# A change to a kernel

A Trainium2 kernel in raw Bass. Each change is traced through the code before it is run; then its result is given, and at the end why.

## The inputs

From the reference program:

~~~python
D_MODEL = 1024
BATCH = 1
SEQ = 1024
DEPTH = 2
CTX_LEN = 256
GRID_W = 64
N_EVEN = (DEPTH + 1) // 2
N_ODD = DEPTH // 2
EPS = 1e-6
M_HEADS = 4
M_HEAD_DIM = D_MODEL // M_HEADS
M_WIDTH = M_HEADS * M_HEAD_DIM
M_CHUNK = 128
M_CONV = 3
P_WINDOWS = (2, 4, 8, 16)
P_GROUPS = len(P_WINDOWS)
P_GROUP_DIM = D_MODEL // P_GROUPS
P_WIDTH = P_GROUPS * P_GROUP_DIM
AB_WIDTH = M_WIDTH + P_WIDTH
N_GATE = 4 * M_HEADS
GATE_OFF = 5 * M_WIDTH + 2 * P_WIDTH
AB_IN = GATE_OFF + N_GATE
A_HEADS = 16
A_KV_HEADS = 4
A_GROUP = A_HEADS // A_KV_HEADS
A_HEAD_DIM = D_MODEL // A_HEADS
A_WIDTH = A_HEADS * A_HEAD_DIM
A_KV_WIDTH = A_KV_HEADS * A_HEAD_DIM
A_WINDOW = 128
A_BLOCK = 128
A_BAND = A_BLOCK + 2 * A_WINDOW
ROPE_BASE = 10000.0
C_IN = 2 * A_WIDTH + 2 * A_KV_WIDTH
f32 = jnp.float32
DEPTH_2 = 1
CHUNK = 64
PLE_DIM = 256
ROPE_THETA = 10000.0
NORM_EPS = 1e-6
GLA_HEADS = 4
GLA_WIDTH = D_MODEL // 2
GLA_DK = GLA_WIDTH // 2 // GLA_HEADS
GLA_DV = GLA_WIDTH // GLA_HEADS
def setup_inputs(seed=0):
    out = dict(first_inputs(seed))
    for name, value in second_inputs(seed + 1).items():
        if name != "x":
            out[name + "_2"] = value
    return out
def setup_inputs(seed=0):
    import zlib
    import numpy as np
    out = dict(_drawn_inputs(seed))
    spreads = {}
    factors = {'g_pre': 2.936,
     'g_post': 4.55,
     'ab_mnorm': 23.19,
     'ab_pool_scale': 8.0,
     'c_sink': 64.0,
     'b_a_2': 3.185,
     'lam_q2_2': 8.0,
     'lam_k2_2': 8.0,
     'norm_ple_2': 3.161,
     'w_a_up_2': 3.201,
     'gla_norm_2': 2.67}
    for name, (base, spread) in spreads.items():
        noise = np.random.default_rng([zlib.crc32(name.encode()), seed]).standard_normal(out[name].shape)
        drawn = base * np.exp(spread * noise) if base else spread * noise
        out[name] = __import__('jax').numpy.asarray(drawn.astype(out[name].dtype))
    for name, factor in factors.items():
        out[name] = (out[name] * factor).astype(out[name].dtype)
    return out
~~~

## The kernel

This version passes the check below. Parts that the changes do not touch are left out, as marked.

~~~python
import math
from contextlib import ExitStack
from dataclasses import dataclass
import numpy as np
import concourse.bass as bass
from concourse import mybir
ALU = mybir.AluOpType
ACT = mybir.ActivationFunctionType
AX = mybir.AxisListType
F32 = mybir.dt.float32
F32R = mybir.dt.float32r
I32 = mybir.dt.int32
P = 128
D = 1024
KT = D // P
T, C = 1024, 256
R = T + C
XT, NT = T // P, R // P
H, DH = 4, 256
AH, AKV, AD = 16, 4, 64
FF = 2816
EPS = 1e-6
NEG = -1e30
# ... lines 24 to 34 left out
        self.eng, self.sem, self.n = eng, sem, n
# ... lines 36 to 41 left out
    def link(self, ins):
        self(ins)
        self.wait()
# ... lines 45 to 50 left out
    def item(self, phase, key, half=False):
# ... lines 52 to 121 left out
        for half in range(2):
# ... lines 123 to 154 left out
class Kern:
    def __init__(self, nc, ins, out, ctx):
# ... lines 157 to 170 left out
        self.one = self.sb(ctx, "one", [P, 1])
# ... lines 172 to 186 left out
        self.out_stored = [ctx.enter_context(nc.semaphore(f"out_stored{s}")) for s in range(2)]
# ... lines 188 to 197 left out
    def sb(self, st, name, shape, dt=F32):
        self.tiles += 1
        tile = st.enter_context(self.nc.sbuf_tensor(f"{name}_{self.tiles}", shape, dt))
        self.offset[name] = self.nc.sbuf_base - 4 * math.prod(shape[1:])
        return tile
# ... lines 203 to 205 left out
    def sem(self, name):
        s = self.nc.alloc_semaphore(name)
        self.phase_sems.append(s)
        return s
# ... lines 210 to 216 left out
        g, at, _ = VECS[name]
# ... lines 218 to 253 left out
        at = {"gqk": 0, "gv": 512, "gg": 1024, "dq": 1552, "dk": 2064, "dv": 2576}
# ... lines 255 to 266 left out
    def load_item(self, sp, n=None):
# ... lines 268 to 289 left out
    def load_phase(self, sp, phase, ahead=3):
# ... lines 291 to 298 left out
    def half(self, key, hi, rounded=True):
        at = HALF if hi else 0
        return (self.Wr if rounded else self.W)[:, self.pl.items[key] % 3, at:at + HALF]
    def split_hi(self, a, key, n=0, of=1):
        at = slice(n * (HALF // of), (n + 1) * (HALF // of))
        if n == 0:
            self.use_item(a, key)
        ins = a.activation(self.half(key, True)[:, at], self.half(key, False, False)[:, at], ACT.Copy)
# ... lines 307 to 309 left out
        at = slice(n * (HALF // of), (n + 1) * (HALF // of))
        if n == 0:
            v.wait_ge(self.w_hi, self.pl.halves[key] + 1)
        ins = v.tensor_tensor(self.half(key, False)[:, at], self.half(key, False, False)[:, at],
                              self.half(key, True)[:, at].bitcast(F32), ALU.subtract)
# ... lines 315 to 336 left out
    def pe_mod_sums(self, pe, wv, MB, done):
# ... lines 338 to 341 left out
        ins.then_inc(done, 1)
    def pe_mod_turn(self, pe, rows, MT, done):
        for t in range(4):
            ins = pe.matmul(MT[:, 2 * t:2 * t + 2], rows[:, t * P:(t + 1) * P], self.sel[:, :], start=True, stop=True)
        ins.then_inc(done, 1)
# ... lines 347 to 358 left out
    ch.link(a.activation(out, ss, ACT.Ln, bias=K.eps[:, :], scale=1.0 / width))
    return a.activation(out, out, ACT.Exp, scale=-0.5)
class Rows:
    def __init__(self, K, st, name, n, gated=False, has_y=True, store=None, n_store=0, depth=2, split=False, shifted=True, spare=None, low=None):
        self.shifted, self.low, self.HL = shifted, low, K.HL
        self.K, self.n, self.gated, self.has_y = K, n, gated, has_y
# ... lines 365 to 367 left out
        self.sq = K.sb(st, name + "_sq", [P, D])[:, :] if spare is None else spare[:, :, P:2 * P]
# ... lines 369 to 404 left out
        ch.link(a.activation(self.sq, bank, ACT.Square, accum_out=self.ss[:, 0, r:r + 1]))
# ... lines 406 to 414 left out
        ch.link(a.activation(self.sq, x, ACT.Square, accum_out=self.ss[:, 2, r:r + 1]))
        rstd(a, ch, self.K, self.ss[:, 3, r:r + 1], self.ss[:, 2, r:r + 1], D).then_inc(self.x_rs, 1)
    def vec_add(self, v, ch, r, key, bank, gg=None):
        K = self.K
# ... lines 419 to 451 left out
    def vec_value(self, v, r, tr, mul, add):
# ... lines 453 to 458 left out
        if self.shifted:
            v.wait_ge(self.ht_done, r + 1)
            v.tensor_tensor(h, h, add.unsqueeze(2).to_broadcast([P, KT, P]), ALU.add).then_inc(self.ht_val, 1)
# ... lines 462 to 465 left out
        at = slice(r * P, (r + 1) * P)
# ... lines 467 to 477 left out
def phase_start(K):
# ... lines 479 to 481 left out
    K.gg_d = K.dram("gg_rows", [3, D])
    K.hl_stack = ExitStack()
    K.HL = K.sb(K.hl_stack, "HT_lo", [P, KT, R], F32R)
    K.pt = K.sb(K.hl_stack, "p_turned", [P, 2, NT, P])
# ... lines 486 to 488 left out
    with ExitStack() as st:
# ... lines 490 to 501 left out
        sq = hv[:, 3, 0:D]
# ... lines 503 to 633 left out
        def _(a):
# ... lines 635 to 642 left out
            a.activation(sil[:, 0, :], K.col("c", 0, 16), ACT.Exp, scale=-1.0).then_inc(s_sil, 1)
# ... lines 644 to 674 left out
        def _(v):
# ... lines 676 to 682 left out
            def scale(q):
# ... lines 684 to 786 left out
    K.g_d = K.dram("g_rows", [2, H, R])
    K.w_d = K.dram("w_rows", [2, H, R])
    K.dec_d = K.dram("decays", [2, H, NT])
def mlstm_part(K, st):
    nc, i, HL = K.nc, K.i, K.HL
    K.y_d = K.dram("y_turned", [P, 16, R])
    order = [[8, 9] + list(range(8)), [9, 8] + list(range(7, -1, -1))]
    S = 2 * NT
# ... lines 795 to 805 left out
    Q = 68
    TURN_AFTER = 4
    slot = [0, 1, 2, 3, 0, 1, 4, 2, 3, 0]
    before = {4: 0, 5: 1, 7: 2, 8: 3, 9: 4}
# ... lines 810 to 823 left out
    sm = K.sb(st, "gate_small", [Q, 4, NT])
# ... lines 825 to 841 left out
    s_in, s_set = K.sem("ml_const_in"), K.sem("ml_set")
# ... lines 843 to 857 left out
    def sync(sp):
        sp.dma_start(mask[:, :, :], mask_d).then_inc(s_in, 16)
        K.load_phase(sp, "mlstm")
    def gpsimd(g):
# ... lines 862 to 871 left out
        for d in range(2):
            g.dma_start(K.w_d[d], carry[64 * d:64 * d + H, :]).then_inc(s_row, 16)
            g.dma_start(K.dec_d[d], sm[64 * d:64 * d + H, 3, :]).then_inc(s_row, 16)
        g.wait_ge(s_row, 96)
        g.dma_start(dec[:, :, :, :], K.dec_d.rearrange("(a d) h c -> a d h c", a=1)
                    .to_broadcast([P, 2, H, NT])).then_inc(s_dec, 16)
        for h in range(H):
            g.wait_ge(s_conv, 4 * h + 4)
            for d in range(2):
                g.dma_start(raw[:, d, 0:R], K.g_d[d, h:h + 1, :].to_broadcast([P, R])).then_inc(s_gr, 16)
            g.wait_ge(s_pt, 2 * h + 2)
            for d in range(2):
                g.dma_start(wr[:, d, :], K.w_d[d, h:h + 1, :].to_broadcast([P, R])).then_inc(s_wr, 16)
# ... lines 885 to 899 left out
    def copy_turned_y(a, h, n):
# ... lines 901 to 903 left out
        for m in range(2):
            ins = a.activation(yt[:, m, c * P:(c + 1) * P], X[:, xi % 2, m * P:(m + 1) * P], ACT.Copy,
                               scale=K.col("ab_mnorm", 2 * h + m))
# ... lines 907 to 1016 left out
    def scalar(a):
        ch = Chain(a, K.a_chain, K.an)
        def weigh_v(h, s):
# ... lines 1020 to 1023 left out
            a.activation(vw[:, d, :], V[:, c, :], ACT.Copy, scale=K.colg[:, 1, d, c, h:h + 1]).then_inc(s_vw, 1)
        def oz_gates(h, n):
# ... lines 1026 to 1030 left out
            if n == 6:
                a.wait_ge(s_num, h * S + 12)
# ... lines 1033 to 1035 left out
            a.activation(e, e, ACT.Exp, scale=-1.0).then_inc(s_oz, 1)
# ... lines 1037 to 1057 left out
        ch.link(a.activation(lf, lf, ACT.Exp, scale=-1.0))
        a.activation(lf, lf, ACT.Ln, bias=K.one[:, :]).then_inc(s_e, 1)
        for h in range(H):
# ... lines 1061 to 1066 left out
            if h == 0:
# ... lines 1068 to 1071 left out
                a.activation(sm[:, 3, :], sm[:, 3, :], ACT.Exp).then_inc(s_x, 1)
# ... lines 1073 to 1109 left out
        K.an = ch.n
    def vector(v):
        ch = Chain(v, K.v_chain, K.vn)
# ... lines 1113 to 1139 left out
        def weigh_q(h, s):
            d, j, c = steps[s]
            if h * S + s >= 4:
                v.wait_ge(s_num, h * S + s - 1)
# ... lines 1144 to 1146 left out
        def finish(h, s):
# ... lines 1148 to 1167 left out
            else:
                v.wait_ge(s_h, h * S + first_visit[c] + 1)
# ... lines 1170 to 1177 left out
        def o_gate(h, n):
            x = hh[:, row[final[n]], :]
            v.wait_ge(s_h, h * S + second_visit[final[n]] + 1)
# ... lines 1181 to 1189 left out
        def gate_scans():
# ... lines 1191 to 1227 left out
            v.tensor_tensor(sm[:, 3, :], sm[:, 1, :], sm[:, 2, :], ALU.subtract).then_inc(s_q, 1)
# ... lines 1229 to 1238 left out
        for h in range(H):
# ... lines 1240 to 1247 left out
            if h == 0:
                gate_cols(2)
                v.memset(V[:, :, DH:DH + 1], 1.0).then_inc(s_set, 1)
                v.wait_ge(s_in, 16)
# ... lines 1252 to 1288 left out
        K.vn = ch.n
# ... lines 1290 to 1299 left out
    def taken(pe, n):
        if n == 0:
            for r in (NT - 2, NT - 1):
                K.wait_read(pe, ("oz", H - 1, r))
        if n == 2:
            pe.wait_ge(s_h, H * S)
# ... lines 1306 to 1310 left out
def in1_part(K, st, rows):
    nc, HL = K.nc, K.HL
    K.q_stack, K.kv_stack = ExitStack(), ExitStack()
    K.QT = K.sb(K.q_stack, "QT", [P, 8, T])
    K.QTr = nc.alloc_sbuf_tensor_at("QT_rounded", [P, 8, T], F32R, offset=K.offset["QT"])
    K.KT = K.sb(K.kv_stack, "KT", [P, 2, R])
    K.V = K.sb(K.kv_stack, "V", [P, NT, 256])
    K.z_d = K.dram("z_turned", [XT, P, 8, P])
# ... lines 1319 to 1338 left out
    s_in, s_qr, s_tq, s_tqr = K.sem("a1_in"), K.sem("a1_rows_ready"), K.sem("a1_turned"), K.sem("a1_turned_read")
# ... lines 1340 to 1355 left out
    def taken(eng):
        for key in gates[-4:]:
            K.wait_read(eng, key)
    def sync(sp):
        rows.left(sp)
        sp.dma_start(cs[:, :, :, :], rot_d.rearrange("(r p) a n -> p r a n", p=P)).then_inc(s_in, 16)
# ... lines 1362 to 1396 left out
        for n, (stage, pair) in enumerate(pairs):
# ... lines 1398 to 1418 left out
    def scalar(a):
        ch = Chain(a, K.a_chain, K.an)
        rows.stored(a)
        for n, (stage, pair) in enumerate(pairs):
            if n in hi_before:
                K.split_hi(a, items[hi_before[n]])
            for m, key in enumerate(pair):
                j = 2 * n + m
                if stage[0] == "az":
# ... lines 1428 to 1435 left out
                    a.activation(e, e, ACT.Exp, scale=-1.0).then_inc(s_ez, 1)
# ... lines 1437 to 1450 left out
        K.an = ch.n
    def vector(v):
        ch = Chain(v, K.v_chain, K.vn)
# ... lines 1454 to 1465 left out
        v.wait_ge(s_in, 16)
        for n, (stage, pair) in enumerate(pairs):
# ... lines 1468 to 1505 left out
        K.vn = ch.n
    return Part(sync, gpsimd, tensor, scalar, vector, turned, (), read, stored, taken, left)
def attend_part(K, st, prev):
    nc, i = K.nc, K.i
    q, s = np.arange(P)[:, None], np.arange(P)[None, :]
    before = np.where(s >= q, 0.0, NEG)
    after = np.where(s <= q, 0.0, NEG)
# ... lines 1513 to 1519 left out
    K.ZT = nc.alloc_sbuf_tensor_at("z_turned_sb", [P, 8, T], F32, offset=ZT_AT)
    K.ZTr = nc.alloc_sbuf_tensor_at("o_turned_lo", [P, 8, T], F32R, offset=ZT_AT)
    msk = K.sb(st, "win_masks", [P, 3, 640])
    room = K.HT[:, :, :].rearrange("p k t -> p (k t)")
    pb = room[:, 0:8 * 644].rearrange("p (j n) -> p j n", n=644)
# ... lines 1525 to 1528 left out
    sm = K.sb(st, "sums", [P, 32])
    PS = K.ps(st, "PS", [P, 8 * 512])
    mk_d = nc.inline_tensor(mk, name="win_masks_d").ap()
    s_in, s_set, s_sk = K.sem("at_in"), K.sem("at_neg_sink"), K.sem("at_sink_put")
    s_z = [K.sem(f"at_z_in{n}") for n in range(XT)]
    s_s = [K.sem(f"at_scores{b}") for b in range(2)]
    s_nm, s_p, s_w = K.sem("at_max"), K.sem("at_probs"), K.sem("at_weights")
# ... lines 1536 to 1540 left out
        bi, p = divmod(u, 8)
        return bi, p, int(bi in (0, XT - 1))
# ... lines 1543 to 1547 left out
        bi, p, c0 = where(u)
        at = scores_at(u, b) + c0
# ... lines 1550 to 1560 left out
    def sync(sp):
        prev.turn(sp)
        sp.dma_start(msk[:, :, :], mk_d).then_inc(s_in, 16)
        sp.dma_start(sraw[:, :], i["c_sink"].to_broadcast([P, AH])).then_inc(s_in, 16)
        prev.left(sp)
        prev.done(sp)
        for bi in range(XT):
# ... lines 1568 to 1570 left out
    def gpsimd(g):
        g.wait_ge(s_set, 1)
        prev.left(g)
        for u in range(NU):
            hd = att_head(where(u)[1], 0)
            if u >= 4:
                g.wait_ge(s_p, 2 * u - 6)
            g.tensor_copy(pb[:, 2 * (u % 4):2 * (u % 4) + 2, 640], sink[:, hd:hd + 5:4]).then_inc(s_sk, 1)
    def tensor(pe):
        def scores(u):
            bi, p, c0 = where(u)
            if u >= 1:
                pe.wait_ge(s_nm, 2 * u)
# ... lines 1584 to 1626 left out
    def scalar(a):
        ch = Chain(a, K.a_chain, K.an)
# ... lines 1629 to 1636 left out
        for u in range(NU + 5):
# ... lines 1638 to 1641 left out
            if u < NU:
                c0 = where(u)[2]
                a.wait_ge(s_sk, u + 1)
                for b in range(2):
# ... lines 1646 to 1648 left out
                    a.wait_ge(s_nm, j + 1)
                    a.activation(probs(u, b)[:, c0 * P:641], probs(u, b)[:, c0 * P:641], ACT.Exp, scale=-1.0,
                                 bias=nm[:, j % 32:j % 32 + 1], accum_out=sm[:, j % 32:j % 32 + 1])\
                        .then_inc(s_p, 1)
# ... lines 1653 to 1657 left out
        K.an = ch.n
    def biggest(v, u, b):
        bi, p, c0 = where(u)
# ... lines 1661 to 1666 left out
        at = scores_at(u, b)
        v.tensor_tensor_reduce(probs(u, b)[:, c0 * P:640], PS[:, blk(at + c0, 5 - c0)], msk[:, which, c0 * P:640],
                               -0.125, sink[:, hd:hd + 1], ALU.add, ALU.min, nm[:, j % 32:j % 32 + 1])\
            .then_inc(s_nm, 1)
    def first_scores(v):
        v.wait_ge(s_in, 32)
# ... lines 1673 to 1676 left out
    K.first_scores = first_scores
    def vector(v):
        ch = Chain(v, K.v_chain, K.vn)
        def weights(u):
            c0 = where(u)[2]
            j = 2 * u % 32
            v.wait_ge(s_p, 2 * u + 2)
# ... lines 1684 to 1711 left out
        K.vn = ch.n
# ... lines 1713 to 1719 left out
    K.x_d = K.dram("x_rows", [T, D])
# ... lines 1721 to 1772 left out
    K.HL = K.ZTr
# ... lines 1774 to 1779 left out
def pool_part(K, st, prev):
# ... lines 1781 to 1790 left out
    rc = K.sb(st, "recip_counts", [P, 2, PADW])
# ... lines 1792 to 1802 left out
    s_in, s_clear, s_df = K.sem("pl_in"), K.sem("pl_clear"), K.sem("pl_df_ready")
# ... lines 1804 to 1812 left out
    def sync(sp):
        prev.done(sp)
        sp.dma_start(pw[:, :, :, :], i["ab_pool_w"][0].rearrange("g (k p) n -> p g k n", p=P)).then_inc(s_in, 16)
        K.load_phase(sp, "pool", 1)
    def gpsimd(g):
        def counts(gi):
            g.dma_start(rc[:, gi % 2, :], rc_d[gi:gi + 1, :].to_broadcast([P, PADW])).then_inc(s_rc[gi % 2], 16)
# ... lines 1820 to 1836 left out
    def tensor(pe):
# ... lines 1838 to 1878 left out
        for gi in range(4):
# ... lines 1880 to 1893 left out
            if gi == 0:
                pe.wait_ge(s_in, 16)
# ... lines 1896 to 1899 left out
    def scalar(a):
        ch = Chain(a, K.a_chain, K.an)
# ... lines 1902 to 1904 left out
        for gi in range(4):
            for ct in range(4):
# ... lines 1907 to 1914 left out
                for rc_, (c0, p0, n) in enumerate(CHUNKS):
# ... lines 1916 to 1931 left out
                    a.activation(e, e, ACT.Exp, scale=-1.0).then_inc(s_ez, 1)
        K.split_hi(a, ("out0", 0, 1))
        K.an = ch.n
    def vector(v):
        ch = Chain(v, K.v_chain, K.vn)
# ... lines 1937 to 2029 left out
        K.vn = ch.n
    def gated(eng):
        eng.wait_ge(s_df, 8)
    def done(eng):
        eng.wait_ge(s_yd, 128)
        eng.wait_ge(K.s_ggd[1], 16)
    def left(eng):
        K.wait_unit(eng, ("p", 3, 3, 2))
    def taken(pe, r):
        if r == 0:
            pe.wait_ge(s_modc, 8)
            return
        for m, rc_ in ((0, 2), (1, 0), (1, 1), (1, 2)):
            key = ("pm", 3, m, rc_)
            if K.pl.units[key] % 4 // 2 == r - 1:
                K.wait_read(pe, key)
        if r == 2:
            pe.wait_ge(s_ggr, 2)
# ... lines 2048 to 2053 left out
def rows_part(K, st, name, key, groups, turned, source, n_store, gg_rows=None, stream=None, ready=None, raw=None, raw_at=0,
# ... lines 2055 to 2093 left out
        K.freed_by[item] = (s_item, (per - 1) * g + kk + 1) if kk < per - 1 else (s_row, groups[g][-1] + 1)
# ... lines 2095 to 2176 left out
    K.early = (early_act, early_vec)
    def scalar(a):
        ch = Chain(a, K.a_chain, K.an)
# ... lines 2180 to 2215 left out
        K.an = ch.n
    def vector(v):
        ch = Chain(v, K.v_chain, K.vn)
# ... lines 2219 to 2269 left out
        K.vn = ch.n
# ... lines 2271 to 2278 left out
    def done(eng):
        eng.wait_ge(B.ht_lo, nr)
        eng.wait_ge(B.stored, 16 * n_store)
    def taken(pe, r):
        pe.wait_ge(s_free if gated else B.x_new, r + 1)
# ... lines 2284 to 2291 left out
    K.HL = K.nc.alloc_sbuf_tensor_at("HT_lo_1", [P, KT, R], F32R, offset=SBUF_TOP - 4 * KT * R)
# ... lines 2293 to 2299 left out
def mix_part(K, st, rows):
    nc, i = K.nc, K.i
    K.z_stack, K.diff_stack = ExitStack(), ExitStack()
    K.KT = K.sb(K.diff_stack, "dKT", [P, 4, T])
    K.V = K.sb(K.diff_stack, "dV", [P, XT, 512])
    K.Zg = K.sb(K.z_stack, "Zg", [P, XT, 512])
    K.QT = K.sb(K.z_stack, "dQT", [P, 4, T])
# ... lines 2307 to 2316 left out
    S = K.HT[:, 2:5, T:R]
    Sd = K.HT[:, 5, T:R]
    gn = K.HT[:, 6:8, T:R]
# ... lines 2320 to 2340 left out
    sq = K.sb(st, "gla_sq", [P, P])
# ... lines 2342 to 2356 left out
    s_in, s_wga, s_pos, s_item = K.sem("mx_in"), K.sem("mx_low_in"), K.sem("mx_pos_in"), K.sem("mx_item_done")
# ... lines 2358 to 2366 left out
        K.freed_by[(stage, 0)] = (s_item, n + 1)
# ... lines 2368 to 2392 left out
    def sync(sp):
# ... lines 2394 to 2397 left out
        for j in range(4):
            sp.dma_start(wup[32 * j:32 * j + 16, :], i["w_a_up_2"][0]).then_inc(s_in, 16)
        sp.dma_start(gn, i["gla_norm_2"].rearrange("a (k n) -> a k n", n=256).to_broadcast([P, 2, 256])).then_inc(s_in, 16)
        sp.dma_start(mk[:, :, :], mk_d).then_inc(s_in, 16)
# ... lines 2402 to 2404 left out
        sp.dma_start(ivr[:, :], inv_d.to_broadcast([P, 32])).then_inc(s_pos, 16)
        K.load_phase(sp, "mix")
    HL = K.HL
    def tensor(pe):
# ... lines 2409 to 2435 left out
        def up():
            pe.wait_ge(s_in, 96)
# ... lines 2438 to 2488 left out
        for n, (stage, pair) in enumerate(pairs):
# ... lines 2490 to 2521 left out
    def scalar(a):
        ch = Chain(a, K.a_chain, K.an)
        rows.done(a)
        for n, (stage, pair) in enumerate(pairs):
# ... lines 2526 to 2529 left out
            for m, key in enumerate(pair):
# ... lines 2531 to 2545 left out
                elif stage == "dv":
                    K.free_bank(a.activation(K.V[:, key[1], :], bank(key), ACT.Copy), key)
                else:
                    z = K.Zg[:, key[1], :]
# ... lines 2550 to 2552 left out
                    ch.link(a.activation(z, z, ACT.Exp, bias=K.cut[:, :], scale=-1.0))
                    ch.link(a.activation(z, z, ACT.Ln, bias=K.one[:, :]))
                    a.activation(z, z, ACT.Exp, scale=-1.0).then_inc(s_sg, 1)
# ... lines 2556 to 2559 left out
            if n == 3:
# ... lines 2561 to 2567 left out
                ch.link(a.activation(e[:, :, :], e[:, :, :], ACT.Exp, scale=-1.0))
                a.activation(e[:, :, :], e[:, :, :], ACT.Ln, bias=K.one[:, :]).then_inc(s_ln, 1)
            if n == 5:
                a.wait_ge(s_b, 2)
                a.activation(gdec[:, :, :], bs[:, :, 63::64], ACT.Exp, scale=1 / 16).then_inc(s_x, 1)
                a.activation(e[:, :, :], bs[:, :, :], ACT.Exp, scale=1 / 16).then_inc(s_e, 1)
            if n == 6:
                a.wait_ge(s_use, 1)
                a.activation(e[:, :, :], bs[:, :, :], ACT.Exp, scale=-1 / 16).then_inc(s_e, 1)
            if n == 13:
                a.preload_act_table_set("trig_and_small")
                a.activation(sn[:, 0, :, :], ang[:, :, :], ACT.Sin).then_inc(s_sin, 1)
                a.activation(sn[:, 1, :, :], ang[:, :, :], ACT.Sin, scale=0.5).then_inc(s_sin, 1)
# ... lines 2581 to 2586 left out
            if 0 <= p < XT:
                a.wait_ge(s_o, p + 1)
                for h in range(4):
                    m, b = divmod(h, 2)
                    ch.link(a.activation(sq[:, :], B[:, b, (2 + m) * P:(3 + m) * P], ACT.Square,
                                         accum_out=ss[:, 0, p, h:h + 1]))
                rstd(a, ch, K, ss[:, 1, p, :], ss[:, 0, p, :], P).then_inc(s_rs, 1)
        K.an = ch.n
    def vector(v):
        ch = Chain(v, K.v_chain, K.vn)
        def angles():
            v.wait_ge(s_pos, 16 * (XT + 1))
            ch.link(v.tensor_copy(posf[:, :], pos[:, :]))
            ch.link(v.tensor_tensor(ang[:, :, :], posf[:, :].unsqueeze(2).to_broadcast([P, XT, 32]),
                                    ivr[:, :].unsqueeze(1).to_broadcast([P, XT, 32]), ALU.mult))
# ... lines 2602 to 2616 left out
        def pick(p):
# ... lines 2618 to 2620 left out
            for w in range(2):
                for b in range(2):
                    ins = v.copy_predicated(am[:, :, b, :], mk[:, w, :].unsqueeze(1).to_broadcast([P, 2, P]),
# ... lines 2624 to 2626 left out
        def state(p):
            v.wait_ge(s_ds, p + 1)
            for c in (2 * p, 2 * p + 1):
                d = B[:, c % 2, 0:256]
                if c:
                    v.wait_ge(s_st, c)
                    ch.link(v.tensor_tensor(Sd, S[:, c % 3, :], d, ALU.add))
                    d = Sd
                v.tensor_tensor(S[:, (c + 1) % 3, :].rearrange("p (m t) -> p m t", t=P),
                                d.rearrange("p (m t) -> p m t", t=P), gdec[:, :, c:c + 1].to_broadcast([P, 2, P]),
                                ALU.mult).then_inc(s_st, 1)
        def gate(n, m, key):
            z = K.Zg[:, key[1], :]
# ... lines 2640 to 2643 left out
            v.tensor_tensor(z, z, gn, ALU.mult).then_inc(s_gate, 1)
        def out(p):
            v.wait_ge(s_rs, p + 1)
            v.wait_ge(s_gate, p + 1)
            for h in range(4):
                m, b = divmod(h, 2)
                z = K.Zg[:, p, h * P:(h + 1) * P]
# ... lines 2651 to 2653 left out
        def rotate(j, key):
# ... lines 2655 to 2663 left out
            c = cs[:, r // 2, r % 2, 0, :].unsqueeze(1).to_broadcast([P, 8, 64])
# ... lines 2665 to 2668 left out
            for q in range(2):
                sgn = cs[:, r // 2, r % 2, 1, 32 * q:32 * q + 32].unsqueeze(1).to_broadcast([P, 8, 32])
# ... lines 2671 to 2674 left out
        rows.done(v)
# ... lines 2676 to 2680 left out
        v.wait_ge(s_in, 96)
        for n, (stage, pair) in enumerate(pairs):
# ... lines 2683 to 2710 left out
            for m, key in enumerate(pair):
                if stage == "gg":
                    gate(n, m, key)
                if stage in ("dq", "dk"):
                    rotate(2 * (n - J0) + m, key)
            if 0 <= p < XT:
                out(p)
        K.vn = ch.n
    part = Part(sync, None, tensor, scalar, vector, turn, (len(jobs) - 2, len(jobs) - 1), keys_ready, gla_done, turns_read, rotated)
    part.sines = lambda eng: eng.wait_ge(s_sin, 2)
    return part
def phase_gla(K):
    pass
def phase_diff_in(K):
    pass
def diff_part(K, st, mix):
# ... lines 2727 to 2733 stand in the diff
    ZL, ZLD = K.ZLr
    room = K.HT[:, :, :].rearrange("p k t -> p (k t)")
    pb = room[:, 0:8 * T].rearrange("p (j m n) -> p j m n", m=2, n=T)
    wt = room[:, 8 * T:10 * T].rearrange("p (j n) -> p j n", n=T)
    nm = K.sb(st, "neg_max", [P, NJ, 2])
    sm = K.sb(st, "sums", [P, NJ, 2])
    rc = K.sb(st, "recip_sums", [P, NJ, 2])
    cw = K.sb(st, "second_share", [P, NJ])
    lam = K.sb(st, "lam", [P, 4])
    lp = K.sb(st, "lam_prod", [P, 64])
    sq = K.sb(st, "o_sq", [P, P])
    ss = K.sb(st, "o_ss", [P, 2, XT, 4])
    K.sb(st, "rot_room", [P, T - (K.nc.sbuf_base - K.offset["neg_max"]) // 4])
    msk = K.sb(st, "chunk_mask", [P, T])
    K.sb(st, "rows_room", [P, 2 * T])
    lv = nc.alloc_sbuf_tensor_at("lam_vecs", [P, 4, 64], F32, offset=K.offset["angle"])
    gn = K.sb(st, "diff_norm_all", [P, 512])
    O = K.ps(st, "O", [P, 2, 512])
    TP = K.ps(st, "TP", [P, T])
    S = K.ps(st, "S", [P, 2, T])
    s_in, s_nm, s_p, s_msk = K.sem("df_in"), K.sem("df_max"), K.sem("df_probs"), K.sem("df_mask")
    s_s = [K.sem(f"df_scores{m}") for m in range(2)]
    s_w, s_t, s_tr, s_pv = K.sem("df_weights"), K.sem("df_turned"), K.sem("df_turned_read"), K.sem("df_pv")
    s_lam, s_le, s_rs, s_z = K.sem("df_lam_arg"), K.sem("df_lam_exp"), K.sem("df_rs"), K.sem("df_z")
# ... lines 2758 to 2769 stand in the diff
            ins = pe.transpose(O[:, bi % 2, h * P:(h + 1) * P], K.QT[:, h, bi * P:(bi + 1) * P], K.ident[:, :])
        ins.then_inc(s_zt, 1)
    def done(eng):
        eng.wait_ge(s_zl, XT)
# ... lines 2774 to 2795 stand in the diff
        def turn(j):
            pe.wait_ge(s_w, j + 1)
            if j >= 1:
                pe.wait_ge(s_tr, j)
            for c in range(j // 4 + 1):
                ins = pe.transpose(TP[:, c * P:(c + 1) * P], pb[:, j % 4, 0, c * P:(c + 1) * P], K.ident[:, :])
            ins.then_inc(s_t, 1)
        def pv(j):
            bi, h = divmod(j, 4)
            pe.wait_ge(s_tr, j + 1)
            if bi >= 2 and h == 0:
                pe.wait_ge(s_zl, bi - 1)
            for c in range(bi + 1):
                ins = pe.matmul(O[:, bi % 2, h * P:(h + 1) * P], wt[:, j % 2, c * P:(c + 1) * P],
# ... lines 2810 to 2823 stand in the diff
            if j < NJ:
# ... lines 2825 to 2832 stand in the diff
                if j == 1:
                    mix.done(pe)
                    mix.ready(pe, XT - 1)
                turn_gla(j // 2)
            if 3 <= j < NJ + 3:
                pv(j - 3)
            if j >= 9 and j % 4 == 1 and j < NJ + 5:
                turn_diff(pe, (j - 9) // 4)
    def scalar(a):
        ch = Chain(a, K.a_chain, K.an)
        def probs(j, m):
            kw = (j // 4 + 1) * P
            a.wait_ge(s_nm, 2 * j + m + 1)
            a.activation(pb[:, j % 4, m, 0:kw], pb[:, j % 4, m, 0:kw], ACT.Exp, scale=-1.0,
                         bias=nm[:, j, m:m + 1], accum_out=sm[:, j, m:m + 1]).then_inc(s_p, 1)
        def take(j):
            kw = (j // 4 + 1) * P
            a.wait_ge(s_t, j + 1)
            if j >= 2:
                a.wait_ge(s_pv, j - 1)
            a.activation(wt[:, j % 2, 0:kw], TP[:, 0:kw], ACT.Copy).then_inc(s_tr, 1)
        def norm(bi):
            a.wait_ge(s_pv, 4 * bi + 4)
            for h in range(4):
                j = 4 * bi + h
                ch.link(a.activation(sq[:, :], O[:, bi % 2, h * P:(h + 1) * P], ACT.Square, scale=rc[:, j, 0:1],
                                     accum_out=ss[:, 0, bi, h:h + 1]))
# ... lines 2860 to 2866 stand in the diff
            a.activation(K.ZH[:, 4:8, bi * P:(bi + 1) * P], O[:, bi % 2, :].rearrange("p (k t) -> p k t", t=P),
                         ACT.Copy).then_inc(s_zh, 1)
        for j in range(NJ + 6):
            if 6 <= j < 14:
                K.split_hi(a, ("out2", 0, 1), j - 6, 8)
            if j < NJ:
                probs(j, 0)
            if 2 <= j < NJ + 2:
                take(j - 2)
            if j < NJ:
                probs(j, 1)
            if j == 0:
                a.wait_ge(s_lam, 2)
                a.activation(lam[:, 0:2], lam[:, 0:2], ACT.Exp).then_inc(s_le, 1)
            if j in gla_steps:
                gla_hi(j // 2)
            if j >= 7 and j % 4 == 3:
                norm((j - 7) // 4)
            if j >= 9 and j % 4 == 1:
                diff_hi((j - 9) // 4)
        K.an = ch.n
    def vector(v):
        ch = Chain(v, K.v_chain, K.vn)
        mix.left(v)
        v.wait_ge(s_msk, 2)
        def biggest(j, m):
            kw = (j // 4 + 1) * P
# ... lines 2894 to 2906 stand in the diff
            v.wait_ge(s_rs, bi + 1)
            r = ss[:, 1, bi, :]
            ch.link(v.tensor_tensor(r, r, rc[:, 4 * bi:4 * bi + 4, 0], ALU.mult))
            for h in range(4):
                ins = v.scalar_tensor_tensor(out=K.QT[:, h, bi * P:(bi + 1) * P], in0=O[:, bi % 2, h * P:(h + 1) * P],
                                             scalar=ss[:, 1, bi, h:h + 1], in1=gn[:, h * P:(h + 1) * P],
                                             op0=ALU.mult, op1=ALU.mult)
# ... lines 2914 to 2920 stand in the diff
            at = slice(bi * P, (bi + 1) * P)
            v.tensor_tensor(ZLD[:, :, at], O[:, bi % 2, :].rearrange("p (k t) -> p k t", t=P),
                            K.ZH[:, 4:8, at].bitcast(F32), ALU.subtract).then_inc(s_zl, 1)
        for j in range(NJ + 6):
            if 16 <= j < 24:
                K.split_lo(v, ("out2", 0, 1), j - 16, 8)
            if j < NJ:
                biggest(j, 0)
                biggest(j, 1)
            if j == 0:
                v.wait_ge(s_in, 64)
                for n in range(2):
                    v.wait_ge(s_lam, n)
                    v.tensor_tensor_reduce(lp[:, :], lv[:, 2 * n, :], lv[:, 2 * n + 1, :], 1.0, 0.0, ALU.mult, ALU.add,
                                           lam[:, n:n + 1]).then_inc(s_lam, 1)
            if j == 6:
                v.wait_ge(s_in, 80)
                ch(v.tensor_scalar(gn[:, :], gn[:, :], 1.0 - lam_init, None, ALU.mult))
            if j == 1:
                v.wait_ge(s_le, 1)
                ch.link(v.tensor_tensor(lam[:, 2:3], lam[:, 1:2], lam[:, 0:1], ALU.subtract))
                ch.link(v.tensor_scalar(lam[:, 3:4], lam[:, 2:3], -lam_init, None, ALU.add))
            if 1 <= j <= NJ:
                weights(j - 1)
            if j - 1 in gla_steps:
                gla_lo((j - 1) // 2)
            if j >= 8 and j % 4 == 0:
                out((j - 8) // 4)
            if j >= 10 and j % 4 == 2:
                diff_lo((j - 10) // 4)
        diff_lo(XT - 1)
        K.vn = ch.n
    return Part(sync, gpsimd, tensor, scalar, vector, turn_diff, (XT - 1,), None, done, taken, done)
def phase_diff(K):
    pass
def phase_out2(K):
    pass
def out2_part(K, st, diff):
    K.uHL = K.nc.alloc_sbuf_tensor_at("HT_lo_ffn", [P, 6, T], F32R, offset=K.base)
    spare = K.nc.alloc_sbuf_tensor_at("row_room", [P, KT, 2 * P], F32, offset=K.base + 4 * 6 * T)
    ZL, ZLD = K.ZLr
    def parts(k, r):
        at = slice(r * P, (r + 1) * P)
        return [ZL[:, r, k, :] if k < 4 else ZLD[:, k - 4, at], K.ZH[:, k, at]]
    def low(r):
        half = slice(T + P * (r % 2), T + P * (r % 2) + P)
# ... lines 2967 to 2987 left out
def load_up(K, sp, j, done):
    dst = K.W[:, up_slots(K)[j % 2], 0:HALF].rearrange("p (k n) -> p k n", n=2 * P)
    for half in range(2):
        c0 = FF * half + P * j
        sp.dma_start(dst[:, :, P * half:P * half + P],
                     K.i["w_up_2"][0][:, c0:c0 + P].rearrange("(k p) n -> p k n", p=P)).then_inc(done, 16)
def up_part(K, st, rows):
    nc = K.nc
    NJ = FF // P
    K.AT = nc.alloc_sbuf_tensor_at("act_turned", [P, NJ, T], F32, offset=K.base + 4 * 6 * T)
    K.ATr = nc.alloc_sbuf_tensor_at("act_turned_rounded", [P, NJ, T], F32R, offset=K.base + 4 * 6 * T)
# ... lines 2999 to 3006 left out
    s_c, s_sq, s_arg, s_e, s_at = (K.sem("up_centre"), K.sem("up_square"), K.sem("up_gelu_arg"),
# ... lines 3008 to 3016 left out
    def sync(sp):
        for j in range(2, NJ):
            K.wait_unit(sp, ("up", j - 2, 1))
            load_up(K, sp, j, K.up_in[j % 2])
        for j in (NJ - 2, NJ - 1):
# ... lines 3022 to 3024 left out
    def tensor(pe):
# ... lines 3026 to 3036 left out
        for n, (j, half) in enumerate(early):
            if half == 0:
                pe.wait_ge(K.up_lo, j + 1)
            if n == 0:
                rows.taken(pe, rows.late[0] - 1)
                rows.ready(pe, 4)
            elif n < 3:
                rows.taken(pe, rows.late[n - 1])
# ... lines 3045 to 3050 left out
        for j, half in early:
            piece(j, half, 1).then_inc(K.gemm_done, 1)
        for j in range(2, NJ):
# ... lines 3054 to 3058 left out
    def scalar(a):
        ch = Chain(a, K.a_chain, K.an)
        rows.done(a)
        for j in range(NJ):
            if 2 <= j and j + 1 < NJ:
                up_w_hi(K, a, j + 1)
            if j == NJ - 1:
                K.split_hi(a, ("down", 0, 0))
                K.early[0](a)
            for half, c in ((0, cg), (1, cv)):
                key = ("up", j, half)
                tile = j + NJ * half
                K.wait_unit(a, key)
                if j >= 2:
                    a.wait_ge(s_at, j - 1)
                a.activation(c[:, j % 2, :], bank(key), ACT.Identity, scale=K.conv_w_col(2, tile),
                             bias=K.col("conv_b_2", tile)).then_inc(s_c, 1)
                if half == 0:
                    K.wait_read(a, key)
                    at = K.AT[:, j, :]
                    a.activation(at, cg[:, j % 2, :], ACT.Square, scale=math.sqrt(CUBE)).then_inc(s_sq, 1)
                    a.wait_ge(s_arg, j + 1)
                    ch.link(a.activation(at, at, ACT.Relu, scale=SLOPE, bias=K.cut[:, :]))
                    ch.link(a.activation(at, at, ACT.Exp, scale=-1.0, bias=K.cut[:, :]))
                    ch.link(a.activation(at, at, ACT.Ln, bias=K.one[:, :]))
                    a.activation(at, at, ACT.Exp, scale=-1.0).then_inc(s_e, 1)
                    if j == 0:
                        up_w_hi(K, a, 2)
        K.an = ch.n
    def vector(v):
        ch = Chain(v, K.v_chain, K.vn)
        rows.done(v)
        def conv(j, half, c):
            key = ("up", j, half)
            tile = j + NJ * half
# ... lines 3094 to 3100 left out
        for j in range(NJ):
            at, g = K.AT[:, j, :], cg[:, j % 2, :]
            if 2 <= j and j + 1 < NJ:
                up_w_lo(K, v, j + 1)
            if j == NJ - 1:
# ... lines 3106 to 3114 left out
            if j == NJ - 1:
# ... lines 3116 to 3118 left out
            v.tensor_tensor(at, at, cv[:, j % 2, :], ALU.mult).then_inc(s_at, 1)
        K.vn = ch.n
    def done(eng):
        eng.wait_ge(s_at, NJ)
    def taken(pe, n):
        K.wait_read(pe, [("up", NJ - 2, 1), ("up", NJ - 1, 0), ("up", NJ - 2, 0)][n])
    def left(eng):
        K.wait_unit(eng, ("up", NJ - 1, 1))
# ... lines 3127 to 3132 left out
    K.HL = K.ATr[:, 0:KT, :]
# ... lines 3134 to 3136 left out
def ple_part(K, st, rows):
# ... lines 3138 to 3146 left out
    ob, sq, wp = K.AT[:, 8:10, :], K.AT[:, 10, :], K.AT[:, 11:13, :]
# ... lines 3148 to 3152 left out
    s_p, s_nf, s_wp, s_out = K.sem("pe_p_in"), K.sem("pe_norm_in"), K.sem("pe_proj_in"), K.out_stored
# ... lines 3154 to 3159 left out
        K.freed_by[item] = (s_item, (per - 1) * g + kk + 1) if kk < per - 1 else (s_row, groups[g][-1] + 1)
    def sync(sp):
        rows.left(sp)
        sp.dma_start(prow, i["p_2"][0, 0].rearrange("(r p) n -> p r n", p=P)).then_inc(s_p, 16)
# ... lines 3164 to 3179 left out
    def tensor(pe):
        def turn(half):
            pe.wait_ge(s_p, 16)
# ... lines 3183 to 3230 left out
    def scalar(a):
        ch = Chain(a, K.a_chain, K.an)
        for s in range(2, len(steps) + 5):
# ... lines 3234 to 3246 left out
            for r in due(s, 1):
# ... lines 3248 to 3251 left out
                a.activation(e, e, ACT.Exp, scale=-1.0).then_inc(s_sg, 1)
# ... lines 3253 to 3256 left out
        K.an = ch.n
# ... lines 3258 to 3282 left out
def phase_gla_in(K):
    K.up_hi, K.up_lo = K.sem("up_w_hi"), K.sem("up_w_lo")
    K.up_in = [K.sem(f"up_w_in{n}") for n in range(2)]
# ... lines 3286 to 3288 left out
    with ExitStack() as st:
        mix = mix_part(K, st, out1)
# ... lines 3291 to 3348 left out
        K = Kern(nc, ins, out, ctx)
# ... lines 3350 to 3373 left out
~~~

## The check

Each version is built for the chip and then run in the instruction-level simulator with its race detector on. The run must end, and the outputs must be finite and agree with the reference within bounds. A version can fail by a data race, a semaphore race, a deadlock, NaN or inf, wrong values, a read of memory that it has not written, or a refusal by the build. The simulator fills memory that was never written with NaN and refuses most reads of bytes that still belong to an earlier tile.

## Change 1, to the kernel above

~~~diff
--- before.py
+++ after.py
@@ -2727,7 +2727,7 @@
     nc, i = K.nc, K.i
     lam_init = 0.8 - 0.6 * math.exp(-0.3 * 0)
     NJ = 4 * XT
-    gla_steps = [1, 3, 5, 7, 9, 11, 13, 14]
+    gla_steps = [1, 3, 5, 7, 9, 11, 13, 15]
     K.ZLr = [nc.alloc_sbuf_tensor_at("z_lo_gla", [P, XT, 4, P], F32R, offset=K.offset["Zg"]),
              nc.alloc_sbuf_tensor_at("z_lo_diff", [P, 4, T], F32R, offset=K.offset["dQT"])]
     K.ZH = nc.alloc_sbuf_tensor_at("z_hi", [P, KT, T], F32R, offset=SBUF_TOP - 4 * KT * T)
@@ -2758,12 +2758,7 @@
     s_gt, s_gh, s_gl = K.sem("df_gla_turned"), K.sem("df_gla_hi"), K.sem("df_gla_lo")
     s_zt, s_zh, s_zl = K.sem("df_z_turned"), K.sem("df_z_hi"), K.sem("df_z_lo")
     def sync(sp):
-        mix.sines(sp)
-        for n, name in enumerate(("lam_q1_2", "lam_k1_2", "lam_q2_2", "lam_k2_2")):
-            sp.dma_start(lv[:, n, :], i[name].to_broadcast([P, 64])).then_inc(s_in, 16)
-        mix.done(sp)
-        sp.wait_ge(s_in, 64)
-        sp.dma_start(gn[:, :], i["diff_norm_2"].to_broadcast([P, 512])).then_inc(s_in, 16)
+        pass
     def turn_diff(pe, bi):
         pe.wait_ge(s_z, bi + 1)
         for h in range(4):
@@ -2774,22 +2769,34 @@
     def taken(pe, n):
         if n == 2:
             pe.wait_ge(s_zl, XT)
+    def s_at(j):
+        return 512 * ((j + 1) % 2) if 2 <= j < 16 else 0
     def gpsimd(g):
+        mix.sines(g)
+        for n, name in enumerate(("lam_q1_2", "lam_k1_2", "lam_q2_2", "lam_k2_2")):
+            g.dma_start(lv[:, n, :], i[name].to_broadcast([P, 64])).then_inc(s_in, 16)
         mix.done(g)
         g.memset(msk[:, :], 0.0).then_inc(s_msk, 1)
         g.wait_ge(s_msk, 1)
         g.memset(msk[0:64, T - 64:T], NEG).then_inc(s_msk, 1)
+        g.wait_ge(s_in, 64)
+        g.dma_start(gn[:, :], i["diff_norm_2"].to_broadcast([P, 512])).then_inc(s_in, 16)
     def tensor(pe):
         def scores(j):
             bi, h = divmod(j, 4)
             kw = (bi + 1) * P
-            if j >= 1:
+            if j == 2:
+                mix.taken(pe)
+            elif 3 <= j < 16:
+                pe.wait_ge(s_nm, 2 * j - 2)
+            elif j >= 1:
                 pe.wait_ge(s_nm, 2 * j)
+            at = s_at(j)
             for c in range(0, kw, 512):
                 n = min(512, kw - c)
                 for m in range(2):
                     half = slice(64 * m, 64 * m + 64)
-                    ins = pe.matmul(S[:, m, c:c + n], K.QT[half, h, bi * P:(bi + 1) * P], K.KT[half, h, c:c + n],
+                    ins = pe.matmul(S[:, m, at + c:at + c + n], K.QT[half, h, bi * P:(bi + 1) * P], K.KT[half, h, c:c + n],
                                     start=True, stop=True)
                     if c + n == kw:
                         ins.then_inc(s_s[m], 1)
@@ -2810,14 +2817,14 @@
                                 K.V[:, c, h * P:(h + 1) * P], start=(c == 0), stop=(c == bi))
             ins.then_inc(s_pv, 1)
         def turn_gla(r):
-            if r >= 2:
-                pe.wait_ge(s_gl, r - 1)
+            if r >= 1:
+                pe.wait_ge(s_gl, r)
             for m in range(4):
-                ins = pe.transpose(S[:, r % 2, 512 + m * P:512 + (m + 1) * P], K.Zg[:, r, m * P:(m + 1) * P],
+                ins = pe.transpose(TP[:, 512 + m * P:512 + (m + 1) * P], K.Zg[:, r, m * P:(m + 1) * P],
                                    K.ident[:, :])
             ins.then_inc(s_gt, 1)
         for j in range(NJ + 6):
-            if j == 16:
+            if j == 18:
                 pe.wait_ge(s_gl, XT)
             if j < NJ and j % 4 == 0:
                 mix.ready(pe, j // 4 + 1)
@@ -2825,8 +2832,6 @@
                 scores(j)
             if j < 2:
                 mix.turn(pe, mix.late[j])
-            if j == 2:
-                mix.taken(pe)
             if 2 <= j < NJ + 2:
                 turn(j - 2)
             if j in gla_steps:
@@ -2860,7 +2865,7 @@
             rstd(a, ch, K, ss[:, 1, bi, :], ss[:, 0, bi, :], P).then_inc(s_rs, 1)
         def gla_hi(r):
             a.wait_ge(s_gt, r + 1)
-            a.activation(K.ZH[:, 0:4, r * P:(r + 1) * P], S[:, r % 2, 512:1024].rearrange("p (k t) -> p k t", t=P),
+            a.activation(K.ZH[:, 0:4, r * P:(r + 1) * P], TP[:, 512:1024].rearrange("p (k t) -> p k t", t=P),
                          ACT.Copy).then_inc(s_gh, 1)
         def diff_hi(bi):
             a.wait_ge(s_zt, bi + 1)
@@ -2894,13 +2899,14 @@
             v.wait_ge(s_s[m], j + 1)
             if j >= 4:
                 v.wait_ge(s_t, j - 3)
-            v.tensor_tensor_reduce(pb[:, j % 4, m, 0:kw], S[:, m, 0:kw], msk[:, T - kw:T], -0.125, -NEG,
+            v.tensor_tensor_reduce(pb[:, j % 4, m, 0:kw], S[:, m, s_at(j):s_at(j) + kw], msk[:, T - kw:T], -0.125, -NEG,
                                    ALU.add, ALU.min, nm[:, j, m:m + 1]).then_inc(s_nm, 1)
         def weights(j):
             kw = (j // 4 + 1) * P
             v.wait_ge(s_p, 2 * j + 2)
             ch.link(v.reciprocal(rc[:, j, :], sm[:, j, :]))
-            ch.link(v.tensor_scalar(cw[:, j:j + 1], sm[:, j, 0:1], rc[:, j, 1:2], lam[:, 3:4], ALU.mult, ALU.mult))
+            ch.link(v.scalar_tensor_tensor(out=cw[:, j:j + 1], in0=sm[:, j, 0:1], scalar=lam[:, 3:4], in1=rc[:, j, 1:2],
+                                           op0=ALU.mult, op1=ALU.mult))
             v.scalar_tensor_tensor(out=pb[:, j % 4, 0, 0:kw], in0=pb[:, j % 4, 1, 0:kw], scalar=cw[:, j:j + 1],
                                    in1=pb[:, j % 4, 0, 0:kw], op0=ALU.mult, op1=ALU.add).then_inc(s_w, 1)
         def out(bi):
@@ -2914,7 +2920,7 @@
             ins.then_inc(s_z, 1)
         def gla_lo(r):
             v.wait_ge(s_gh, r + 1)
-            v.tensor_tensor(ZL[:, r, :, :], S[:, r % 2, 512:1024].rearrange("p (k t) -> p k t", t=P),
+            v.tensor_tensor(ZL[:, r, :, :], TP[:, 512:1024].rearrange("p (k t) -> p k t", t=P),
                             K.ZH[:, 0:4, r * P:(r + 1) * P].bitcast(F32), ALU.subtract).then_inc(s_gl, 1)
         def diff_lo(bi):
             v.wait_ge(s_zh, bi + 1)
~~~

### Trace

1. The diff, in order.
   - `gla_steps`: last entry 14 becomes 15.
   - `sync` becomes `pass`. The four `lam` DMAs into `lv` and the `gn` DMA move to `gpsimd`, with `mix.sines`, `mix.done` and the `s_in` waits.
   - `s_at(j)` is new: 512 for even j in 2..15, else 0.
   - `scores`: `mix.taken(pe)` at j=2, `s_nm >= 2j-2` for 3..15, else `2j`. The output is `S[:, m, at+c:...]`.
   - `turn_gla`, `gla_hi`, `gla_lo` move from `S[:, r % 2, 512:...]` to `TP[:, 512:1024]`. The wait becomes `s_gl >= r`, for r >= 1.
   - The full `s_gl` wait moves from j=16 to j=18, and `mix.taken` leaves its place before `turn(0)`.
   - `biggest` reads at `s_at(j)`. `cw` is computed by `scalar_tensor_tensor`.

2. Banks relative to the first of this phase: O has 0 and 1, TP has 2 and 3, S[m=0] has 4 and 5, S[m=1] has 6 and 7. For j=0..15, kw is 128 to 512, so a score tile fits one bank per m. s_at gives 0, 0, 512, 0, 512, ..., 512 (j=14), 0 (j=15). From j=16 kw is 640 or more, the offset is 0 and both banks are used. The highest column is 1024, in bounds.

3. Does `scores` overwrite unread scores? j=1 waits `s_nm >= 2`, so both reads of j=0 are done. j=2 writes banks 5 and 7, which neither j=0 nor j=1 used. j=3 returns to 4 and 6 and waits for 4, which is `biggest(1, 1)`. j=4 waits for 6, the last read of j=2 in banks 5 and 7. j=15 waits for 28, covering j=13. j=16 is outside `3 <= j < 16`, takes `s_nm >= 32`, and so covers j=14 and j=15 before both banks are reused.

4. Can `biggest` read the wrong half? Writer and reader both use `s_at(j)`, and `v.wait_ge(s_s[m], j + 1)` precedes the read. With `biggest(j)` on one bank, the PE may write j+1 on the other, so no bank is shared. At j=0 to 1 the offset is equal, but the j=1 wait is full. At m=0, the PE may still write m=1, a different bank.

5. Does `pb` suffer from scores running ahead? Its slots are filled by `biggest`, still behind `s_t >= j-3`. The PE run-ahead does not touch `pb`.

6. GLA turns in bank 3. `turn_gla(0)` is at PE step 1. r=1 is at step 3 and waits `s_gl >= 1`, which `gla_lo(0)` gives after waiting `s_gh >= 1`. Hence the ACT read, the DVE read and the next PE write follow each other. r=7 is at step 15 and waits for 7. `15 // 2` is 7 on PE and ACT, and the DVE uses `(j-1) // 2` at its step 16, also 7. Each r occurs once.

7. Does `turn` share bank 3? For turn(0)..turn(15) kw is at most 512, bank 2 only. turn(16) writes `TP[:, 512:640]` at PE step 18, after `if j == 18: pe.wait_ge(s_gl, XT)`. `take(16)` follows `s_t`. `gla_lo(7)` is therefore finished before bank 3 is reused.

8. Deadlock through the single GLA slot? PE step 2r+1 needs `gla_lo(r-1)` at DVE step 2r. That step needs scores(2r), issued at PE step 2r, and weights(2r-1), whose exps are at ACT step 2r-1. ACT needs turn(2r-3), at PE step 2r-1, and `gla_hi(r-1)` needs turn_gla(r-1), also at step 2r-1. All lie earlier on the PE. For r=7: PE 15 needs DVE 14, which needs PE 14 and ACT 13. At step 18, `s_gl = 8` needs DVE step 16 and scores(16), issued at PE step 16. No cycle.

9. First use of the moved banks. scores(2) in banks 5 and 7 comes after `mix.done(pe)`, `mix.ready(pe, XT - 1)` and `mix.taken(pe)`. Before the change, those banks were first written by turn_gla(0) at step 1 (bank 5, behind done and ready) and turn_gla(1) at step 3 (bank 7, behind taken too). The new waits cover both.

10. turn_gla(0) now writes bank 3 at step 1, after `mix.turn(pe, mix.late[1])` but before `mix.taken(pe)` at step 2. Could the late mix turn still be unread in bank 3? The home of the late turns is in left-out lines. The printed waits are suggestive: `mix.ready(pe, XT - 1)` stood before the bank 5 write, which fits late turn 0 in bank 5 and late turn 1 in bank 7, and fits `mix.taken` now preceding scores(2). They do not exclude TP, since the old `mix.taken` also preceded turn(0) in bank 2. This remains open; a fault here would be an unordered overwrite or bank conflict.

11. Can `mix.taken` at its new place deadlock? It is now earlier than scores(2), but the late turns are already issued at steps 0 and 1, and the diff's own DVE work on j=2 is not a printed input to it. The bodies of the mix readers are left out.

12. DMAs on GpSimd. `mix.sines(g)` waits `s_sin >= 2`, so both Sin reads of `ang` are over before `lv` lands on its offset. `gn` follows `mix.done(g)` as before. Broadcast sources without cast are plain copies. The four share `s_in`, but the only partial total waited for is 64, all four full counts, and gn is issued after g has seen 64. The DVE waits 64 before reading `lv` and 80 before `gn`. A late `lv` delays `gn`, not the mask: both memsets precede the `s_in` wait.

13. Mask ordering: `g.wait_ge(s_msk, 1)` still separates the overlapping memsets; the DVE waits for 2.

14. `cw`: sm * lam * rc in place of sm * rc * lam, a rounding difference only. in0, in1 and out are `[P, 1]` SBUF, starting at partition 0, and the scalar is a `[P, 1]` pointer. Is the result safe as the next operand? The Trainium skill's VectorE page says a same-engine statistic used as the next scalar is read stale without a semaphore. The new call still sits inside `ch.link(...)`, as does the reciprocal that writes rc. lam[:, 3:4] was linked at j=1 before weights(0).

15. Weighing. Score rotation, the GLA slot, the step 18 handover and the DMA move all close on printed lines. The riskiest new access is turn_gla(0) in bank 3; the nearest closing lines are `mix.done(pe)` and `mix.ready(pe, XT - 1)` ahead of it, supported by the wait pattern but not proven. The forecast is a pass, with a data race on that bank as the main alternative.

Verdict before the run: it passes the check (chance of passing: 71 in 100).

### Result

The version passed the check. It also gave the right result on a Trainium2 chip.

## Why change 1 passed

A near version was refused by the build:

~~~text
AssertionError: tensor_scalar on nc.gpsimd: op0=divide and op1=mult must each be one of bypass, add, subtract, mult, max, min, is_equal, is_gt, is_ge, is_le, is_lt, the Pool engine's TENSOR_SCALAR op set (neuron-cc: NCC_IXCG966 "Instruction engine check failed (Pool)"; a bit-vector op pair is a Vector-engine-only form there, NCC_IBIR766). not_equal and the bit-vector ops run on nc.vector.tensor_scalar; divide, pow, mod and abs_max on neither engine's tensor_scalar
  line 3364, in build: phase(K)
  line 3324, in phase_gla_in: @block.gpsimd
  line 3327, in _: diff.gpsimd(g)
[cut]
~~~

From that version to this one (the hunks that bear on the fault; 5 others are left out):

~~~diff
--- before.py
+++ after.py
@@ -2783,8 +2782,4 @@
         g.wait_ge(s_in, 64)
         g.dma_start(gn[:, :], i["diff_norm_2"].to_broadcast([P, 512])).then_inc(s_in, 16)
-        g.wait_ge(s_lam, 3)
-        for j in range(NJ):
-            g.wait_ge(s_p, 2 * j + 2)
-            g.tensor_scalar(cw[:, j:j + 1], sm[:, j, 0:1], sm[:, j, 1:2], lam[:, 3:4], ALU.divide, ALU.mult)                .then_inc(s_cw, 1)
     def tensor(pe):
         def scores(j):
@@ -2910,7 +2905,7 @@
             kw = (j // 4 + 1) * P
             v.wait_ge(s_p, 2 * j + 2)
-            v.wait_ge(s_cw, j + 1)
-            if j % 4 == 3:
-                ch.link(v.reciprocal(rc[:, j - 3:j + 1], sm[:, j - 3:j + 1, 0]))
+            ch.link(v.reciprocal(rc[:, j, :], sm[:, j, :]))
+            ch.link(v.scalar_tensor_tensor(out=cw[:, j:j + 1], in0=sm[:, j, 0:1], scalar=lam[:, 3:4], in1=rc[:, j, 1:2],
+                                           op0=ALU.mult, op1=ALU.mult))
             v.scalar_tensor_tensor(out=pb[:, j % 4, 0, 0:kw], in0=pb[:, j % 4, 1, 0:kw], scalar=cw[:, j:j + 1],
                                    in1=pb[:, j % 4, 0, 0:kw], op0=ALU.mult, op1=ALU.add).then_inc(s_w, 1)
~~~

The score rotation has the most new ordering. `s_at(j)` sends consecutive score tiles for j = 1..15 to alternating banks. The wait `pe.wait_ge(s_nm, 2 * j - 2)` makes the PE wait for both reads of tile j-2, which last used the same banks. Tile 16 spans both banks and takes the full `2 * j` wait. The GLA turns are held by `pe.wait_ge(s_gl, r)`, and `if j == 18: pe.wait_ge(s_gl, XT)` stands before `turn(16)`, the first probability turn to enter their bank.

The near version shows a different limit, one of engine and operation. It computed `cw` in the `gpsimd` body with `g.tensor_scalar(..., ALU.divide, ALU.mult)`. The message names this pair, `op0=divide and op1=mult`, on `nc.gpsimd`. It lists the permitted operations, which include `mult` but not `divide`, and adds that `divide` runs on neither engine's `tensor_scalar`.

The passing version has no Pool loop for `cw`. `v.reciprocal(rc[:, j, :], sm[:, j, :])` supplies the reciprocal, so a multiplication replaces the division, and `v.scalar_tensor_tensor` on the Vector engine uses only `ALU.mult` twice. Both are wrapped in `ch.link`, so `rc` and `cw` are complete before the next instruction reads them. The operation rule comes from the message.

The trace in hindsight. The forecast was right. Steps 3, 6, 7 and 8 decided it: the `2 * j - 2` wait, the single GLA slot, the handover at step 18 and the absence of a cycle. Step 10 left open whether `turn_gla(0)` in bank 3 could meet an unread late turn, and step 11 whether the earlier `mix.taken(pe)` could block. Both rested on left-out bodies. The pass shows that the checker found no race or deadlock there, without showing the lines responsible; the chip gave the right result too. Step 12 took from left-out lines that the offset of `angle` is the `ang` tile and that the DMAs make no cast. Step 14 checked shapes, start partitions and links of the new `cw`, but did not name the operation limit that the near version met.

To carry over. When small arithmetic moves between engines, check each ALU operation against the set the builder allows for that instruction on that engine. When score tiles start alternating between banks, check that the relaxed wait still covers the last reader of the same bank, and that the first tile spanning both banks takes the full wait.
